# A change to a kernel

A Trainium2 kernel in Tile for eight cores. Each change is traced through the code before it is run; then its result is given, and at the end why.

## The inputs

From the reference program:

~~~python
D_MODEL = 1024
BATCH = 1
SEQ = 256
DEPTH = 2
HEAD_DIM = 64
D_MIX = D_MODEL
N_HEADS_TOTAL = D_MIX // HEAD_DIM
N_HEADS_DIL = N_HEADS_TOTAL // 2
N_LRU_BLOCKS = N_HEADS_TOTAL // 4
N_HEADS_SB = N_HEADS_TOTAL // 4
W_DIL = N_HEADS_DIL * HEAD_DIM
W_LRU = N_LRU_BLOCKS * HEAD_DIM
W_SB = N_HEADS_SB * HEAD_DIM
D_IN = 4 * W_DIL + 2 * W_LRU + 4 * W_SB
ROPE_DIM = HEAD_DIM // 4
ROPE_THETA = 500000.0
DILATED_PATTERNS = ((128, 1), (512, 4), (2048, 16))
CONV_WIDTH = 4
LRU_C = 8.0
Q_BLOCK = 128
EPS = 1e-6
kernel_name = 'hybrid_dilated_rglru_stickbreaking'
_drawn_inputs = setup_float32
def setup_float32(seed: int = 0) -> dict:
    key = jax.random.key(0)
    ks = jax.random.split(key, 13)
    f32 = jnp.float32
    x = jax.random.normal(ks[0], (BATCH, SEQ, D_MODEL), f32)
    norm_gain = 1.0 + 0.02 * jax.random.normal(ks[1], (DEPTH, D_MODEL), f32)
    w_in = jax.random.normal(ks[2], (DEPTH, D_MODEL, D_IN), f32) * D_MODEL ** -0.5
    conv_w = jax.random.normal(ks[3], (DEPTH, CONV_WIDTH, W_LRU), f32) * CONV_WIDTH ** -0.5
    conv_b = 0.01 * jax.random.normal(ks[4], (DEPTH, W_LRU), f32)
    gate_a_w = jax.random.normal(ks[5], (DEPTH, N_LRU_BLOCKS, HEAD_DIM, HEAD_DIM), f32) * HEAD_DIM ** -0.5
    gate_a_b = 0.01 * jax.random.normal(ks[6], (DEPTH, N_LRU_BLOCKS, HEAD_DIM), f32)
    gate_x_w = jax.random.normal(ks[7], (DEPTH, N_LRU_BLOCKS, HEAD_DIM, HEAD_DIM), f32) * HEAD_DIM ** -0.5
    gate_x_b = 0.01 * jax.random.normal(ks[8], (DEPTH, N_LRU_BLOCKS, HEAD_DIM), f32)
    u = jax.random.uniform(ks[9], (DEPTH, W_LRU), f32, minval=0.9, maxval=0.999)
    a0 = u ** (1.0 / LRU_C)
    lru_lambda = jnp.log(a0) - jnp.log1p(-a0)
    w_out = jax.random.normal(ks[10], (DEPTH, D_MIX, D_MODEL), f32) * D_MIX ** -0.5
    final_gain = 1.0 + 0.02 * jax.random.normal(ks[11], (D_MODEL,), f32)
    return {'x': x, 'norm_gain': norm_gain, 'w_in': w_in, 'conv_w': conv_w, 'conv_b': conv_b,
            'gate_a_w': gate_a_w, 'gate_a_b': gate_a_b, 'gate_x_w': gate_x_w, 'gate_x_b': gate_x_b,
            'lru_lambda': lru_lambda, 'w_out': w_out, 'final_gain': final_gain}
def setup_float32(seed=0):
    import zlib
    import numpy as np
    out = dict(_drawn_inputs(seed))
    spreads = {}
    factors = {'norm_gain': 4.688,
     'conv_b': 3.54,
     'gate_a_b': 29.979,
     'gate_x_b': 26.581,
     'final_gain': 8.008}
    for name, (base, spread) in spreads.items():
        noise = np.random.default_rng([zlib.crc32(name.encode()), seed]).standard_normal(out[name].shape)
        drawn = base * np.exp(spread * noise) if base else spread * noise
        out[name] = __import__('jax').numpy.asarray(drawn.astype(out[name].dtype))
    for name, factor in factors.items():
        out[name] = (out[name] * factor).astype(out[name].dtype)
    return out
def setup_inputs():
    return {k: jnp.asarray(v).astype(jnp.bfloat16) for k, v in setup_float32(0).items()}
~~~

## The kernel

This version passes the check below. Lines that stand in the diff are not repeated here, as marked.

~~~python
import numpy as np
import ml_dtypes
from concourse import mybir
import concourse.bass as bass
BF = mybir.dt.bfloat16
F32 = mybir.dt.float32
HF = mybir.dt.float16
# ... lines 8 to 16 stand in the diff
GROUPS = [list(range(8))]
def input_shard_spec():
    return {
        "w_out": (None, None, CORES),
        "conv_w": (None, None, PAIR),
        "conv_b": (None, PAIR),
        "gate_a_w": (None, PAIR, None, "hbm"),
        "gate_a_b": (None, PAIR, "hbm"),
        "gate_x_w": (None, PAIR, None, "hbm"),
        "gate_x_b": (None, PAIR, "hbm"),
        "lru_lambda": (None, CORES),
        "final_gain": (CORES,),
    }
def _tables():
    bf = ml_dtypes.bfloat16
    q = np.arange(128)[:, None]
    k = np.arange(128)[None, :]
    def logc(delta):
        c = ((delta >= 0) & (delta <= 128)).astype(np.float64)
# ... lines 36 to 47 stand in the diff
    s = 8.0 ** -0.5
    c16 = np.concatenate([np.cos(ang), np.cos(ang)], 0) * s
    s16 = np.concatenate([-np.sin(ang), np.sin(ang)], 0) * s
    rope = np.concatenate([c16, s16], 0).astype(np.float32)
    sel = np.zeros((8, 64, 32))
    for r in range(8):
        for j in range(32):
            sel[r, (r % 2) * 32 + j, j] = 1.0
    return cb, rope, sel.astype(bf)
def flat(ap):
    return ap.rearrange("p a b -> p (a b)")
def kernel(tc, ins, outs):
    nc = tc.nc
    out = outs[0]
    x_d, w_d, wo_d = ins["x"], ins["w_in"], ins["w_out"]
    cb_np, rope_np, sel_np = _tables()
    cb_d = nc.inline_tensor(cb_np, name="cb")
    rope_d = nc.inline_tensor(rope_np, name="rope")
# ... lines 66 to 145 stand in the diff
        epst = tl([128, 1], F32, "epst")
        V.memset(epst[:], EPS)
        xl = [tl([65, 259], HF, f"xl{l}") for l in range(2)]
        wc = [tl([65, 4, 96], BF, f"wc{l}") for l in range(2)]
        for l in range(2):
            V.memset(w[l][:, :, L0 + 80:L0 + 96], 0.0)
            V.memset(w[l][:, :, L0 + 112:L0 + 128], 0.0)
# ... lines 153 to 192 stand in the diff
            for j in range(4):
                V.tensor_scalar(wc[l][0:64, j, :], gw[:, l, :], cwf[:, l, j:j + 1], None, ALU.mult)
            bp = pt([1, 96], "m")
# ... lines 196 to 210 stand in the diff
        sqo = tl([128, 256], BF, "sqo")
        ssp = tl([128, 2], F32, "ssp")
        ssall = tl([128, 8, 2], F32, "ssall")
        hown = tl([128, 256], BF, "hown")
# ... lines 215 to 382 stand in the diff
                finall = tl([128, 8, 130], F32, "finall")
                fss = fin[:, 128:130]
# ... lines 385 to 394 stand in the diff
                with tc.collective(replica_groups=GROUPS, shared_outs=[finall[:]], sems=1) as cc:
                    inc = cc.remote_dma_broadcast_einops(finall[:], fin[:], remote_sem=cc.sems[0], repeat="R p f -> S p R f")
                    cc.wait_inc(cc.sems[0], inc, acquire=[finall[:]])
                fr = tl([128, 2], F32, "fr")
                V.tensor_reduce(fr[:], finall[:, :, 128:130].rearrange("p r t -> p t r"), AX.X, ALU.add)
                S.activation(fr[:], fr[:], AF.Ln, scale=1.0 / 1024, bias=epst[:])
                S.activation(fr[:], fr[:], AF.Exp, scale=-0.5)
                ot = tl([128, 2, 1024], BF, "ot")
                for t in range(2):
                    V.tensor_scalar(ot[:, t, :].rearrange("p (r c) -> p r c", r=8), finall[:, :, t * 64:(t + 1) * 64].bitcast(BF), fr[:, t:t + 1], None, ALU.mult)
                    eng = nc.sync if t == 0 else nc.scalar
                    eng.dma_start(out=out[0, t * 128:(t + 1) * 128, :], in_=ot[:, t, :])
~~~

## The check

Each version is built for the chip and then run in the instruction-level simulator with its race detector on. The run must end, and the outputs must be finite and agree with the reference within bounds. A version can fail by a data race, a semaphore race, a deadlock, NaN or inf, wrong values, a read of memory that it has not written, or a refusal by the build. The simulator fills memory that was never written with NaN and refuses most reads of bytes that still belong to an earlier tile. Tile gives a tile its slot at its first write; tiles of one tag take their slots in the order in which the code first writes them, while other ready work may be reordered; a deadlock over slots is found when the kernel is built.

## Change 1, to the kernel above

~~~diff
--- before.py
+++ after.py
@@ -8,9 +8,10 @@
 AF = mybir.ActivationFunctionType
 ALU = mybir.AluOpType
 AX = mybir.AxisListType
+ET = mybir.EngineType
 NEG = -30000.0
 EPS = 1e-6
-BIG = 1e19
+LOW = -43.0
 A0, B0, L0, G0, V0, NC = 0, 128, 256, 384, 512, 608
 CORES = ("core_a", "core_b", "hbm")
 PAIR = ("core_a", "core_b")
@@ -36,12 +37,8 @@
         c += (delta >= 0) & (delta % 4 == 0)
         c += (delta >= 0) & (delta % 16 == 0)
         v = np.where(c > 0, np.log(np.maximum(c, 1)), NEG)
-        hi = v.astype(bf)
-        lo = np.where(c > 0, v - hi.astype(np.float64), 0.0).astype(bf)
-        return hi, lo
-    h0, l0 = logc(q - k)
-    h1, l1 = logc(128 + q - k)
-    cb = np.stack([h0, h1, h0, l0, l1, l0], axis=1).astype(bf)
+        return v
+    cb = np.stack([logc(q - k), logc(128 + q - k), logc(q - k)], axis=1).astype(np.float16)
     pos = np.arange(256, dtype=np.float64)
     inv = 500000.0 ** (-np.arange(0, 16, 2, dtype=np.float64) / 16)
     ang = inv[:, None] * pos[None, :]
@@ -66,80 +63,92 @@
     sel_d = nc.inline_tensor(sel_np, name="sel")
     V, S, P, T = nc.vector, nc.scalar, nc.gpsimd, nc.tensor
     with tc.sbuf_pool(name="sb", bufs=1) as sb, tc.psum_pool(name="ps", bufs=1) as ps, \
-            nc.allow_non_contiguous_dma(reason="small parameter loads"):
+            nc.allow_non_contiguous_dma(reason="small parameter loads"), \
+            tc.manual_schedule(engines={ET.PE, ET.Activation, ET.DVE, ET.SP}):
         def tl(shape, dt, name):
             return sb.tile(shape, dt, name=name)
         def pt(shape, tag, dt=F32):
             return ps.tile(shape, dt, tag=tag, name=tag)
         xn = tl([128, 2, 1024], BF, "xn")
-        for t in range(2):
-            nc.sync.dma_start(out=xn[:, t, :], in_=x_d[0, t * 128:(t + 1) * 128, :])
-        pid = nc.sync.partition_id()
-        pair = pid >> 1
         ng = tl([8, 128], BF, "ng")
         gw = tl([64, 2, 96], BF, "gw")
         gbr = tl([1, 2, 64], BF, "gbr")
         cw = tl([64, 2, 4], BF, "cw")
         cvb = tl([64, 2], BF, "cvb")
         lam = tl([32, 2], BF, "lam")
-        q_ = nc.scalar
-        q_.dma_start(out=ng[:], in_=ins["norm_gain"][0, :].rearrange("(k p) -> k p", p=128))
-        q_.dma_start(out=lam[:], in_=ins["lru_lambda"][:, :].rearrange("l c -> c l"))
-        q_.dma_start(out=cw[:], in_=ins["conv_w"][:, :, :].rearrange("l w c -> c l w"))
-        q_.dma_start(out=gw[:, :, 0:32], in_=ins["gate_a_w"][:, 0, :, :].rearrange("l i o -> i l o"))
-        q_.dma_start(out=gw[:, :, 32:64], in_=ins["gate_x_w"][:, 0, :, :].rearrange("l i o -> i l o"))
+        for t in range(2):
+            nc.scalar.dma_start(out=xn[:, t, :], in_=x_d[0, t * 128:(t + 1) * 128, :])
         S.preload_act_table_set("natural_log_exp_and_others")
+        nc.scalar.dma_start(out=gw[:, :, 0:32], in_=ins["gate_a_w"][:, 0, :, :].rearrange("l i o -> i l o"))
+        nc.scalar.dma_start(out=gw[:, :, 32:64], in_=ins["gate_x_w"][:, 0, :, :].rearrange("l i o -> i l o"))
+        nc.sync.dma_start(out=ng[:], in_=ins["norm_gain"][0, :].rearrange("(k p) -> k p", p=128))
+        pid = nc.sync.partition_id()
+        pair = pid >> 1
         w = [tl([128, 8, NC], BF, f"w{l}") for l in range(2)]
         wo = [tl([128, 8, 128], BF, f"wo{l}") for l in range(2)]
         def wload(l, c0, n, src):
             nc.sync.dma_start(
                 out=w[l][:, :, c0:c0 + n],
                 in_=w_d[l].rearrange("(k p) e -> p k e", p=128)[:, :, bass.ds(src, n)])
-        xs_nat = tl([128, 2, 128], BF, "xs_nat")
-        hgb = tl([128, 1], BF, "hgb")
-        for l in range(2):
+        def wload_first(l):
             wload(l, L0, 64, pair * 64 + 2048)
+            wload(l, G0, 64, pid * 64 + 1536)
+            wload(l, G0 + 64, 32, pid * 32 + 2304)
+            wload(l, G0 + 96, 32, pid * 32 + 3328)
+        def wload_q(l):
             wload(l, A0, 64, pid * 64)
             wload(l, A0 + 64, 64, pair * 64 + 2560)
+        def wload_kv(l):
             wload(l, B0, 64, pid * 64 + 512)
-            if l == 0:
-                nc.sync.dma_start(out=gw[:, 0, 64:96], in_=sel_d[bass.ds(pid, 1), :, :].rearrange("a i o -> i (a o)"))
             wload(l, B0 + 64, 64, pair * 64 + 2816)
             wload(l, V0 + 64, 32, pid * 32 + 3072)
             wload(l, V0, 64, pid * 64 + 1024)
-            wload(l, G0 + 64, 32, pid * 32 + 2304)
-            wload(l, G0 + 96, 32, pid * 32 + 3328)
-            wload(l, G0, 64, pid * 64 + 1536)
-            if l == 0:
-                nc.sync.dma_start(out=xs_nat[:], in_=x_d[0].rearrange("(t p) d -> p t d", p=128)[:, :, bass.ds(pid * 128, 128)])
-                nc.sync.dma_start(out=hgb[:], in_=ins["norm_gain"][1, bass.ds(pid * 128, 128)].rearrange("(p a) -> p a", a=1))
+        def woload(l):
             nc.sync.dma_start(out=wo[l][0:64, :, :], in_=wo_d[l, 0:512, :].rearrange("(r p) e -> p r e", p=64))
             nc.sync.dma_start(out=wo[l][64:96, :, :], in_=wo_d[l, 512:768, :].rearrange("(r p) e -> p r e", p=32))
             nc.sync.dma_start(out=wo[l][96:128, :, :], in_=wo_d[l, 768:1024, :].rearrange("(r p) e -> p r e", p=32))
-        gen = tl([128, 6, 128], BF, "gen")
+        xs_nat = tl([128, 2, 128], BF, "xs_nat")
+        hgb = tl([128, 1], BF, "hgb")
+        wload_first(0)
+        nc.sync.dma_start(out=gw[:, 0, 64:96], in_=sel_d[bass.ds(pid, 1), :, :].rearrange("a i o -> i (a o)"))
+        wload_q(0)
+        wload_kv(0)
+        nc.sync.dma_start(out=xs_nat[:], in_=x_d[0].rearrange("(t p) d -> p t d", p=128)[:, :, bass.ds(pid * 128, 128)])
+        nc.sync.dma_start(out=hgb[:], in_=ins["norm_gain"][1, bass.ds(pid * 128, 128)].rearrange("(p a) -> p a", a=1))
+        woload(0)
+        wload_first(1)
+        wload_q(1)
+        zer = tl([128, 256], HF, "zer")
+        V.memset(zer[:], 0.0)
+        gen = tl([128, 8, 128], HF, "gen")
         V.memset(gen[:, 0, :], 0.0)
         P.affine_select(out=gen[:, 0, :], in_=gen[:, 0, :], pattern=[[-1, 128]], base=0, channel_multiplier=1, compare_op=ALU.not_equal, fill=1.0)
         rope = tl([128, 2, 256], F32, "rope")
         V.memset(rope[:, 0, :], 8.0 ** -0.5)
         V.memset(rope[:, 1, :], 0.0)
+        P.dma_start(out=cw[:], in_=ins["conv_w"][:, :, :].rearrange("l w c -> c l w"))
+        P.dma_start(out=gbr[:, :, 0:32], in_=ins["gate_a_b"][:, 0, :].unsqueeze(0))
+        P.dma_start(out=gbr[:, :, 32:64], in_=ins["gate_x_b"][:, 0, :].unsqueeze(0))
+        P.dma_start(out=cvb[:], in_=ins["conv_b"][:, :].rearrange("l c -> c l"))
+        P.dma_start(out=lam[:], in_=ins["lru_lambda"][:, :].rearrange("l c -> c l"))
         P.dma_start(out=rope[0:16, 0, :], in_=rope_d[0:16, :])
         P.dma_start(out=rope[64:80, 1, :], in_=rope_d[16:32, :])
         P.dma_start(out=rope[96:112, 1, :], in_=rope_d[16:32, :])
-        P.dma_start(out=gbr[:, :, 0:32], in_=ins["gate_a_b"][:, 0, :].unsqueeze(0))
-        P.dma_start(out=gbr[:, :, 32:64], in_=ins["gate_x_b"][:, 0, :].unsqueeze(0))
-        P.dma_start(out=cvb[:], in_=ins["conv_b"][:, :].rearrange("l c -> c l"))
-        cb = tl([128, 6, 128], BF, "cbt")
+        cb = tl([128, 3, 128], HF, "cbt")
         P.dma_start(out=cb[:], in_=cb_d[:, :, :])
-        fg = tl([128, 128], BF, "fg")
-        P.dma_start(out=fg[:], in_=ins["final_gain"][:].partition_broadcast(128))
         V.memset(gen[:, 1:4, :], 0.0)
         for i in (1, 3):
             P.affine_select(out=gen[:, i, :], in_=gen[:, i, :], pattern=[[1, 128]], base=0, channel_multiplier=-1, compare_op=ALU.is_gt, fill=NEG)
         V.memset(gen[:, 4, :], -1.0)
-        P.affine_select(out=gen[:, 4, :], in_=gen[:, 4, :], pattern=[[-1, 128]], base=0, channel_multiplier=1, compare_op=ALU.is_gt, fill=0.0)
+        P.affine_select(out=gen[:, 4, :], in_=gen[:, 4, :], pattern=[[-1, 128]], base=0, channel_multiplier=1, compare_op=ALU.is_ge, fill=0.0)
         V.memset(gen[:, 5, :], -1.0)
+        V.memset(gen[:, 6:8, :], 0.0)
+        shc = flat(gen[:, 6:8, :])
+        P.affine_select(out=shc, in_=shc, pattern=[[-1, 256]], base=1, channel_multiplier=1, compare_op=ALU.not_equal, fill=1.0)
         ident, zmask, tri, mones = gen[:, 0, :], gen[:, 1:4, :], gen[:, 4, :], gen[:, 5, :]
-        onesr = tl([128, 128], BF, "onesr")
+        fg = tl([128, 128], BF, "fg")
+        P.dma_start(out=fg[:], in_=ins["final_gain"][:].partition_broadcast(128))
+        onesr = tl([128, 128], HF, "onesr")
         V.memset(onesr[:], 1.0)
         onec = tl([128, 1], BF, "onec")
         V.memset(onec[:], 1.0 / 1024)
@@ -153,40 +162,47 @@
             V.memset(xl[l][0:64, 0:3], 0.0)
             V.memset(xl[l][64:65, :], 1.0)
             V.memset(wc[l][64:65, :, :], 0.0)
-        ngp = pt([128, 8], "m", BF)
-        T.transpose(ngp[:], ng[:], gen[0:8, 0, 0:8])
-        ngT = tl([128, 8], F32, "ngT")
-        V.tensor_copy(ngT[:], ngp[:])
-        ss = tl([128, 2], F32, "ss")
+        dmy = pt([128, 256], "D")
+        def dummy(n):
+            for _ in range(n):
+                T.matmul(dmy[:], zer[:, 0:128], zer[:], start=True, stop=True)
+        dummy(20)
+        cwf = tl([64, 2, 4], F32, "cwf")
+        hgain = tl([128, 1], F32, "hgain")
+        lamf = tl([32, 2], F32, "lamf")
+        le = tl([32, 2], F32, "le")
+        lsl = tl([32, 2], F32, "lsl")
+        ss = tl([128, 3], F32, "ss")
         junk = tl([128, 1024], BF, "junk")
         junk2 = tl([128, 1024], BF, "junk2")
         S.activation(junk[:], xn[:, 0, :], AF.Square, accum_out=ss[:, 0:1])
-        V.scalar_tensor_tensor(junk2[:], xn[:, 1, :], 1.0, xn[:, 1, :], ALU.mult, ALU.mult, accum_out=ss[:, 1:2])
+        V.scalar_tensor_tensor(junk2[:, 0:512], xn[:, 1, 0:512], 1.0, xn[:, 1, 0:512], ALU.mult, ALU.mult, accum_out=ss[:, 1:2])
+        S.activation(junk2[:, 512:1024], xn[:, 1, 512:1024], AF.Square, accum_out=ss[:, 2:3])
+        ngp = pt([128, 8], "m")
+        ngT = tl([128, 8], F32, "ngT")
+        T.matmul(ngp[:], ng[:], gen[0:8, 0, 0:8], start=True, stop=True)
+        V.tensor_copy(ngT[:], ngp[:])
+        V.tensor_tensor(ss[:, 1:2], ss[:, 1:2], ss[:, 2:3], ALU.add)
         rs = tl([128, 2], F32, "rs")
         dr = tl([128, 2, 128], HF, "dr")
-        S.activation(rs[:], ss[:], AF.Ln, scale=1.0 / 1024, bias=epst[:])
+        S.activation(rs[:], ss[:, 0:2], AF.Ln, scale=1.0 / 1024, bias=epst[:])
         S.activation(rs[:], rs[:], AF.Exp, scale=-0.5)
         for t in range(2):
             V.tensor_scalar(dr[:, t, :], ident, rs[:, t:t + 1], None, ALU.mult)
+        dummy(4)
         hT = tl([128, 8, 256], HF, "hT")
-        for k in range(8):
-            tp = pt([128, 256], ("tp0", "tp1", "G", "Z")[k % 4])
+        def trans(k):
+            tp = pt([128, 256], ("tp1", "Z", "B", "A")[k % 4])
             for t in range(2):
                 T.matmul(tp[:, t * 128:(t + 1) * 128], xn[:, t, k * 128:(k + 1) * 128], dr[:, t, :], start=(t == 0), stop=(t == 1))
             if k % 2 == 0:
                 V.tensor_scalar(hT[:, k, :], tp[:], ngT[:, k:k + 1], None, ALU.mult)
             else:
                 S.mul(hT[:, k, :], tp[:], ngT[:, k:k + 1])
-        cwf = tl([64, 2, 4], F32, "cwf")
-        hgain = tl([128, 1], F32, "hgain")
-        lamf = tl([32, 2], F32, "lamf")
-        le = tl([32, 2], F32, "le")
-        lsl = tl([32, 2], F32, "lsl")
-        def prep_rot(l):
-            for c in (A0, B0):
-                dst = L0 + (64 if c == A0 else 96)
-                P.tensor_copy(w[l][:, :, dst:dst + 8], w[l][:, :, c + 8:c + 16])
-                P.tensor_copy(w[l][:, :, dst + 8:dst + 16], w[l][:, :, c:c + 8])
+        def prep_rot(l, c):
+            dst = L0 + (64 if c == A0 else 96)
+            P.tensor_copy(w[l][:, :, dst:dst + 8], w[l][:, :, c + 8:c + 16])
+            P.tensor_copy(w[l][:, :, dst + 8:dst + 16], w[l][:, :, c:c + 8])
         def prep_conv(l):
             if l == 1:
                 V.tensor_copy(gw[:, 1, 64:96], gw[:, 0, 64:96])
@@ -196,15 +212,8 @@
             T.matmul(bp[:], cvb[:, l:l + 1], gw[:, l, :], start=True, stop=True)
             V.tensor_tensor(wc[l][64:65, 3, 0:64], bp[:, 0:64], gbr[:, l, :], ALU.add)
             V.tensor_copy(wc[l][64:65, 3, 64:96], bp[:, 64:96])
-        prep_rot(0)
-        V.tensor_copy(cwf[:], cw[:])
-        prep_conv(0)
-        V.tensor_copy(lamf[:], lam[:])
-        S.activation(le[:], lamf[:], AF.Abs)
-        S.activation(le[:], le[:], AF.Exp, scale=-1.0)
-        S.activation(le[:], le[:], AF.Ln, bias=1.0)
-        V.tensor_scalar(lamf[:], lamf[:], 0.0, 8.0, ALU.min, ALU.mult)
-        V.scalar_tensor_tensor(lsl[:], le[:], -8.0, lamf[:], ALU.mult, ALU.add)
+        prep_rot(0, A0)
+        prep_rot(0, B0)
         yall = [tl([128, 8, 256], HF, f"yall{l}") for l in range(2)]
         hall = tl([128, 8, 256], BF, "hall")
         hg = tl([128, 256], BF, "hg")
@@ -215,168 +224,205 @@
         for l in range(2):
             W = w[l]
             h = hT if l == 0 else hall
+            def mm(p, c0, n, k):
+                T.matmul(p, W[:, k, c0:c0 + n], h[:, k, :], start=(k == 0), stop=(k == 7))
             def projT(tag, c0, n):
                 p = pt([128, 256], tag)
                 for k in range(8):
-                    T.matmul(p[0:n, :], W[:, k, c0:c0 + n], h[:, k, :], start=(k == 0), stop=(k == 7))
+                    mm(p[0:n, :], c0, n, k)
                 return p
-            pL = projT("L", L0, 128)
-            pA = projT("A", A0, 128)
+            gs = tl([128, 256], F32, f"gs{l}")
+            eg = tl([128, 256], F32, f"eg{l}")
+            sg = tl([128, 256], F32, f"sg{l}")
+            eri = tl([64, 256], F32, f"eri{l}")
             Cr, Sr, rbc, rtok = rope[:, 0, :], rope[:, 1, :], None, None
-            if l == 1:
+            if l == 0:
+                pX = pt([64, 256], "L")
+                pG = pt([128, 256], "G")
+                for k in range(4):
+                    trans(k)
+                for k in range(8):
+                    mm(pX[:], L0, 64, k)
+                    if k < 4:
+                        trans(k + 4)
+                S.copy(xl[l][0:64, 3:259], pX[:])
+                V.tensor_copy(cwf[:], cw[:])
+                prep_conv(0)
+                for k in range(8):
+                    mm(pG[:], G0, 128, k)
+                S.copy(gs[:], pG[:])
+                V.tensor_copy(lamf[:], lam[:])
+                S.activation(le[:], lamf[:], AF.Abs)
+                S.activation(le[:], le[:], AF.Exp, scale=-1.0)
+                S.activation(le[:], le[:], AF.Ln, bias=1.0)
+                V.tensor_scalar(lamf[:], lamf[:], 0.0, 8.0, ALU.min, ALU.mult)
+                V.scalar_tensor_tensor(lsl[:], le[:], -8.0, lamf[:], ALU.mult, ALU.add)
+            else:
+                pL = projT("L", L0, 128)
+                pG = projT("G", G0, 128)
                 ssr = tl([128, 2], F32, "ssr")
                 V.tensor_reduce(ssr[:], ssall[:].rearrange("p r t -> p t r"), AX.X, ALU.add)
                 rtok = tl([128, 2], F32, "rtok")
                 S.activation(rtok[:], ssr[:], AF.Ln, bias=epst[:])
                 S.activation(rtok[:], rtok[:], AF.Exp, scale=-0.5)
                 dr2 = tl([128, 2, 128], HF, "dr2")
-                rp = pt([128, 256], "m")
+                rp = pt([128, 256], "Z")
                 for t in range(2):
                     V.tensor_scalar(dr2[:, t, :], ident, rtok[:, t:t + 1], None, ALU.mult)
                     T.matmul(rp[:, t * 128:(t + 1) * 128], onesr[:], dr2[:, t, :], start=(t == 0), stop=(t == 1))
                 rbc = tl([128, 256], F32, "rbc")
                 S.copy(rbc[:], rp[:])
                 crt = tl([128, 2, 256], F32, "crt")
+                V.tensor_tensor(xl[l][0:64, 3:259], pL[0:64, :], rbc[0:64, :], ALU.mult)
+                V.tensor_tensor(gs[:], pG[:], rbc[:], ALU.mult)
                 V.tensor_tensor(crt[:, 0, :], rope[:, 0, :], rp[:], ALU.mult)
                 P.tensor_tensor(crt[:, 1, :], rope[:, 1, :], rbc[:], ALU.mult)
                 Cr, Sr = crt[:, 0, :], crt[:, 1, :]
-            if l == 0:
-                S.copy(xl[l][0:64, 3:259], pL[0:64, :])
-            else:
-                V.tensor_tensor(xl[l][0:64, 3:259], pL[0:64, :], rbc[0:64, :], ALU.mult)
-            pB = projT("B", B0, 128)
+            V.tensor_scalar(eg[:], gs[:], LOW, None, ALU.max)
+            S.activation(eg[:], eg[:], AF.Exp, scale=-1.0)
             pg = pt([96, 256], "m")
             for j in range(4):
                 T.matmul(pg[:], wc[l][:, j, :], xl[l][:, j:j + 256], start=(j == 0), stop=(j == 3))
+            V.tensor_scalar(eri[:], pg[0:64, :], LOW, None, ALU.max)
+            S.activation(eri[:], eri[:], AF.Exp, scale=-1.0)
+            pA = projT("A", A0, 128)
+            S.activation(eg[:], eg[:], AF.Ln, bias=1.0)
+            S.activation(eri[:], eri[:], AF.Ln, bias=1.0)
+            S.activation(eri[:], eri[:], AF.Exp, scale=-1.0)
+            qT = tl([128, 256], HF, f"qT{l}")
+            kT = tl([128, 256], HF, f"kT{l}")
+            V.tensor_tensor(qT[:], pA[:], Cr, ALU.mult)
+            pB = projT("B", B0, 128)
+            if l == 0:
+                pR = pt([128, 256], "tp1")
+                for k in range(8):
+                    mm(pR[64:128, :], L0 + 64, 64, k)
+            else:
+                pR = pL
+            la = tl([128, 4, 256], F32, f"la{l}")
+            a, ix, m, hl = (la[64:96, i, :] for i in range(4))
+            S.activation(a, eri[0:32, :], AF.Exp, scale=lsl[:, l:l + 1])
+            S.activation(eg[:], eg[:], AF.Exp, scale=-1.0)
+            P.tensor_tensor(sg[:], gs[:], eg[:], ALU.mult)
+            tqk = tl([32, 2, 256], HF, f"tqk{l}")
+            V.tensor_tensor(tqk[:, 0, :], pR[64:96, :], Sr[64:96, :], ALU.mult)
+            V.tensor_tensor(tqk[:, 1, :], pR[96:128, :], Sr[96:128, :], ALU.mult)
+            V.tensor_tensor(kT[:], pB[:], Cr, ALU.mult)
+            pZ = pt([128, 3, 128], "Z")
+            T.matmul(flat(pZ[:]), ident, flat(zmask), start=True, stop=False)
+            pS = pt([128, 3, 128], "A")
+            T.matmul(flat(pS[:]), ident, flat(cb[:]), start=True, stop=False)
+            pW = pt([128, 3, 128], "L")
+            T.matmul(flat(pW[:]), ident, flat(zmask), start=True, stop=False)
+            T.matmul(flat(pZ[:, 0:2, :]), kT[64:128, 0:128], qT[64:128, :], start=False, stop=False)
+            T.matmul(pZ[:, 2, :], kT[64:128, 128:256], qT[64:128, 128:256], start=False, stop=True)
+            ez = tl([128, 3, 128], F32, f"ez{l}")
+            V.tensor_scalar(ez[:], pZ[:], -LOW, None, ALU.min)
+            S.activation(ez[:], ez[:], AF.Exp)
+            V.tensor_tensor(qT[0:32, :], qT[0:32, :], tqk[:, 0, :], ALU.add)
+            V.tensor_tensor(kT[0:32, :], kT[0:32, :], tqk[:, 1, :], ALU.add)
+            T.matmul(pS[:, 0, :], qT[0:64, 0:128], kT[0:64, 0:128], start=False, stop=False)
+            T.matmul(flat(pS[:, 1:3, :]), qT[0:64, 128:256], kT[0:64, :], start=False, stop=True)
+            V.scalar_tensor_tensor(m, a, 0.99999994, a, ALU.min, ALU.mult)
+            S.activation(m, m, AF.Ln, scale=-1.0, bias=1.0)
+            S.activation(ez[:], ez[:], AF.Ln, bias=1.0)
             pv = pt([128, 2, 96], "tp1")
             for t in range(2):
                 for k in range(8):
                     T.matmul(pv[:, t, :], h[:, k, t * 128:(t + 1) * 128], W[:, k, V0:V0 + 96], start=(k == 0), stop=(k == 7))
             v = tl([128, 2, 96], HF, f"v{l}")
-            qT = tl([128, 256], HF, f"qT{l}")
-            kT = tl([128, 256], HF, f"kT{l}")
-            V.tensor_tensor(qT[:], pA[:], Cr, ALU.mult)
-            tqk = tl([32, 2, 256], HF, f"tqk{l}")
-            V.tensor_tensor(tqk[:, 0, :], pL[64:96, :], Sr[64:96, :], ALU.mult)
-            V.tensor_tensor(tqk[:, 1, :], pL[96:128, :], Sr[96:128, :], ALU.mult)
-            V.tensor_tensor(kT[:], pB[:], Cr, ALU.mult)
-            pZ = pt([128, 3, 128], "Z")
-            T.matmul(flat(pZ[:]), ident, flat(zmask), start=True, stop=False)
-            T.matmul(flat(pZ[:, 0:2, :]), kT[64:128, 0:128], qT[64:128, :], start=False, stop=False)
-            T.matmul(pZ[:, 2, :], kT[64:128, 128:256], qT[64:128, 128:256], start=False, stop=True)
-            V.tensor_tensor(qT[0:32, :], qT[0:32, :], tqk[:, 0, :], ALU.add)
-            V.tensor_tensor(kT[0:32, :], kT[0:32, :], tqk[:, 1, :], ALU.add)
-            pS = pt([128, 3, 128], "A")
-            T.matmul(flat(pS[:]), ident, flat(cb[:, 0:3, :]), start=True, stop=False)
-            T.matmul(flat(pS[:]), ident, flat(cb[:, 3:6, :]), start=False, stop=False)
-            T.matmul(pS[:, 0, :], qT[0:64, 0:128], kT[0:64, 0:128], start=False, stop=False)
-            T.matmul(flat(pS[:, 1:3, :]), qT[0:64, 128:256], kT[0:64, :], start=False, stop=True)
-            pG = projT("G", G0, 128)
-            eri = tl([64, 256], F32, f"eri{l}")
-            S.activation(eri[:], pg[0:64, :], AF.Exp, scale=-1.0)
-            V.tensor_scalar(eri[:], eri[:], BIG, None, ALU.min)
-            S.activation(eri[:], eri[:], AF.Ln, bias=1.0)
-            S.activation(eri[:], eri[:], AF.Exp, scale=-1.0)
-            la = tl([128, 4, 256], F32, f"la{l}")
-            a, ix, m, hl = (la[64:96, i, :] for i in range(4))
-            zc = tl([128, 3, 128], F32, f"zc{l}")
-            zl = tl([128, 3, 128], F32, f"zl{l}")
-            V.tensor_scalar(zc[:], pZ[:], 43.0, None, ALU.min)
-            S.activation(zl[:], zc[:], AF.Exp)
             nm = tl([128, 2], F32, f"nm{l}")
             V.tensor_reduce(nm[:, 0:1], pS[:, 0, :], AX.X, ALU.max, negate=True)
             V.tensor_reduce(nm[:, 1:2], flat(pS[:, 1:3, :]), AX.X, ALU.max, negate=True)
-            S.activation(zl[:], zl[:], AF.Ln, bias=1.0)
             pe = tl([128, 3, 128], HF, f"pe{l}")
             sm = tl([128, 2], F32, f"sm{l}")
+            S.activation(m, m, AF.Exp, scale=0.5)
             S.activation(pe[:, 0, :], pS[:, 0, :], AF.Exp, bias=nm[:, 0:1], accum_out=sm[:, 0:1])
             S.activation(flat(pe[:, 1:3, :]), flat(pS[:, 1:3, :]), AF.Exp, bias=nm[:, 1:2], accum_out=sm[:, 1:2])
+            V.tensor_tensor(ix, pg[64:96, :], eri[32:64, :], ALU.mult)
+            sp = tl([128, 3, 128], HF, f"sp{l}")
+            V.scalar_tensor_tensor(sp[:], pZ[:], 30000.0, ez[:], ALU.min, ALU.max)
+            T.matmul(flat(pW[:]), tri, flat(sp[:]), start=False, stop=False)
+            T.matmul(pW[:, 1, :], mones, sp[:, 2, :], start=False, stop=True)
+            stick = tl([128, 3, 128], HF, f"stick{l}")
+            S.activation(stick[:], pW[:], AF.Exp)
             for t in range(2):
                 if l == 0:
-                    S.copy(v[:, t, :], pv[:, t, :])
+                    V.tensor_copy(v[:, t, :], pv[:, t, :])
                 else:
-                    S.mul(v[:, t, :], pv[:, t, :], rtok[:, t:t + 1])
-            sp = tl([128, 3, 128], HF, f"sp{l}")
-            V.scalar_tensor_tensor(sp[:], pZ[:], 30000.0, zl[:], ALU.min, ALU.max)
-            lsg = tl([128, 3, 128], HF, f"lsg{l}")
-            P.tensor_tensor(lsg[:], zc[:], zl[:], ALU.subtract)
-            pW = pt([128, 3, 128], "L")
-            T.matmul(pW[:, 2, :], tri, sp[:, 2, :], start=True, stop=False)
-            T.matmul(flat(pW[:, 0:2, :]), tri, flat(sp[:, 0:2, :]), start=False, stop=False)
-            T.matmul(pW[:, 1, :], mones, sp[:, 2, :], start=False, stop=False)
-            T.matmul(flat(pW[:]), ident, flat(lsg[:]), start=False, stop=True)
-            ws = tl([128, 3, 128], HF, f"ws{l}")
-            S.activation(ws[:], pW[:], AF.Exp)
-            S.activation(a, eri[0:32, :], AF.Exp, scale=lsl[:, l:l + 1])
-            V.tensor_tensor(ix, pg[64:96, :], eri[32:64, :], ALU.mult)
-            V.scalar_tensor_tensor(m, a, 0.99999994, a, ALU.min, ALU.mult)
-            S.activation(m, m, AF.Ln, scale=-1.0, bias=1.0)
-            S.activation(m, m, AF.Exp, scale=0.5)
+                    V.tensor_scalar(v[:, t, :], pv[:, t, :], rtok[:, t:t + 1], None, ALU.mult)
+            pd = pt([128, 2, 32], "tp1")
+            T.matmul(pd[:, 0, :], shc[:, 0:128], v[:, 0, 64:96], start=True, stop=False)
+            T.matmul(pd[:, 1, :], shc[:, 128:256], v[:, 0, 64:96], start=False, stop=False)
+            T.matmul(pd[:, 1, :], shc[:, 0:128], v[:, 1, 64:96], start=False, stop=True)
+            dv = tl([128, 2, 32], HF, f"dv{l}")
+            V.tensor_tensor(dv[:], pd[:], v[:, :, 64:96], ALU.subtract)
+            V.tensor_tensor(ix, ix, m, ALU.mult)
             rsm = tl([128, 2], F32, f"rsm{l}")
             dg = tl([128, 2, 128], HF, f"dg{l}")
-            pPT = pt([128, 3, 128], "tp1")
+            V.reciprocal(rsm[:], sm[:])
+            for t in range(2):
+                V.tensor_scalar(dg[:, t, :], ident, rsm[:, t:t + 1], None, ALU.mult)
+            pPT = pt([128, 3, 128], "B")
             pT = tl([128, 3, 128], HF, f"pT{l}")
-            for t in range(2):
-                V.reciprocal(rsm[:, t:t + 1], sm[:, t:t + 1])
-                V.tensor_scalar(dg[:, t, :], ident, rsm[:, t:t + 1], None, ALU.mult)
             for b in range(3):
                 T.matmul(pPT[:, b, :], pe[:, b, :], dg[:, min(b, 1), :], start=True, stop=True)
-            V.tensor_copy(pT[:], pPT[:])
-            py = pt([64, 256], "B")
-            T.matmul(py[:, 0:128], v[:, 0, 0:64], pT[:, 0, :], start=True, stop=True)
-            T.matmul(py[:, 128:256], v[:, 0, 0:64], pT[:, 1, :], start=True, stop=False)
+            S.copy(pT[:], pPT[:])
+            y = tl([128, 256], HF, f"y{l}")
+            V.tensor_tensor_scan(hl, a, ix, 0.0, ALU.mult, ALU.add)
+            V.tensor_tensor(y[64:96, :], hl, sg[64:96, :], ALU.mult)
+            pys = pt([32, 256], "Z")
+            T.matmul(pys[:], v[:, 0, 64:96], shc, start=True, stop=False)
+            T.matmul(pys[:, 128:256], v[:, 1, 64:96], shc[:, 0:128], start=False, stop=False)
+            T.matmul(pys[:], dv[:, 0, :], flat(stick[:, 0:2, :]), start=False, stop=False)
+            T.matmul(pys[:, 128:256], dv[:, 1, :], stick[:, 2, :], start=False, stop=True)
+            py = pt([64, 256], "tp1")
+            T.matmul(py[:], v[:, 0, 0:64], flat(pT[:, 0:2, :]), start=True, stop=False)
             T.matmul(py[:, 128:256], v[:, 1, 0:64], pT[:, 2, :], start=False, stop=True)
-            eg = tl([128, 256], F32, f"eg{l}")
-            sg = tl([128, 256], F32, f"sg{l}")
-            gs = pG
-            if l == 1:
-                gs = tl([128, 256], F32, "gs")
-                V.tensor_tensor(gs[:], pG[:], rbc[:], ALU.mult)
-            S.activation(eg[:], gs[:], AF.Exp, scale=-1.0)
-            V.tensor_scalar(eg[:], eg[:], BIG, None, ALU.min)
-            S.activation(eg[:], eg[:], AF.Ln, bias=1.0)
-            S.activation(eg[:], eg[:], AF.Exp, scale=-1.0)
-            V.tensor_tensor(sg[:], gs[:], eg[:], ALU.mult)
-            V.tensor_tensor(ix, ix, m, ALU.mult)
-            V.tensor_tensor_scan(hl, a, ix, 0.0, ALU.mult, ALU.add)
-            pys = pt([32, 256], "tp0")
-            T.matmul(pys[:, 0:128], v[:, 0, 64:96], ws[:, 0, :], start=True, stop=True)
-            T.matmul(pys[:, 128:256], v[:, 0, 64:96], ws[:, 1, :], start=True, stop=False)
-            T.matmul(pys[:, 128:256], v[:, 1, 64:96], ws[:, 2, :], start=False, stop=True)
-            y = tl([128, 256], HF, f"y{l}")
+            V.tensor_tensor(y[96:128, :], pys[:], sg[96:128, :], ALU.mult)
             V.tensor_tensor(y[0:64, :], py[:], sg[0:64, :], ALU.mult)
-            V.tensor_tensor(y[64:96, :], hl, sg[64:96, :], ALU.mult)
-            V.tensor_tensor(y[96:128, :], pys[:], sg[96:128, :], ALU.mult)
-            if l == 0:
-                prep_rot(1)
-                prep_conv(1)
-                V.tensor_copy(hgain[:], hgb[:])
             Y = yall[l]
-            pieces = ((0, 96), (96, 128))
-            with tc.collective(replica_groups=GROUPS, shared_outs=[Y[:]], sems=2) as cc:
+            pieces = ((64, 96), (96, 128), (0, 64))
+            with tc.collective(replica_groups=GROUPS, shared_outs=[Y[:]], sems=3) as cc:
                 incs = [cc.remote_dma_broadcast_einops(Y[p0:p1], y[p0:p1, :], remote_sem=cc.sems[i], repeat="R p f -> S p R f")
                         for i, (p0, p1) in enumerate(pieces)]
                 for i, (p0, p1) in enumerate(pieces):
                     cc.wait_inc(cc.sems[i], incs[i], acquire=[Y[p0:p1]])
             if l == 0:
+                V.memset(w[1][:, 0, B0:B0 + 1], 0.0)
+                V.memset(w[1][:, 0, B0 + 64:B0 + 65], 0.0)
+                V.memset(w[1][:, 0, V0:V0 + 1], 0.0)
+                V.memset(w[1][:, 0, V0 + 64:V0 + 65], 0.0)
+                wload_kv(1)
+                prep_conv(1)
+                V.tensor_copy(hgain[:], hgb[:])
+                prep_rot(1, A0)
+                prep_rot(1, B0)
                 po = pt([128, 256], "A")
                 for t in range(2):
                     T.matmul(po[:, t * 128:(t + 1) * 128], xs_nat[:, t, :], ident, start=(t == 0), stop=False)
-                for p0, p1 in pieces:
+                dummy(8)
+                for i, (p0, p1) in enumerate(pieces):
                     for r in range(8):
-                        T.matmul(po[:], wo[0][p0:p1, r, :], Y[p0:p1, r, :], start=False, stop=(r == 7 and p1 == 128))
-                V.tensor_scalar(hg[:], po[:], hgain[:], None, ALU.mult)
+                        T.matmul(po[:], wo[0][p0:p1, r, :], Y[p0:p1, r, :], start=False, stop=(r == 7 and i == 2))
                 S.activation(sqo[:], po[:], AF.Square)
-                V.tensor_copy(hown[:], po[:])
+                for t in range(2):
+                    c = slice(t * 128, t * 128 + 128)
+                    V.tensor_scalar(hg[:, c], po[:, c], hgain[:], None, ALU.mult)
                 pss = pt([128, 2], "B")
                 for t in range(2):
                     T.matmul(pss[:, t:t + 1], sqo[:, t * 128:(t + 1) * 128], onec[:], start=(t == 0), stop=(t == 1))
                 V.tensor_copy(ssp[:], pss[:])
+                V.tensor_copy(hown[:], po[:])
+                dummy(12)
                 with tc.collective(replica_groups=GROUPS, shared_outs=[hall[:], ssall[:]], sems=2) as cc:
-                    inc = cc.remote_dma_broadcast_einops(hall[:], hg[:], remote_sem=cc.sems[0], repeat="R p f -> S p R f")
+                    inc = cc.remote_dma_broadcast_einops(hall[:, :, 0:128], hg[:, 0:128], remote_sem=cc.sems[0], repeat="R p f -> S p R f")
                     inc2 = cc.remote_dma_broadcast_einops(ssall[:], ssp[:], remote_sem=cc.sems[1], repeat="R p f -> S p R f")
+                    inc += cc.remote_dma_broadcast_einops(hall[:, :, 128:256], hg[:, 128:256], remote_sem=cc.sems[0], repeat="R p f -> S p R f")
+                    cc.wait_inc(cc.sems[1], inc2, acquire=[ssall[:]])
                     cc.wait_inc(cc.sems[0], inc, acquire=[hall[:]])
-                    cc.wait_inc(cc.sems[1], inc2, acquire=[ssall[:]])
+                V.memset(wo[1][:, 0, 0:1], 0.0)
+                woload(1)
             else:
                 fin = tl([128, 130], F32, "fin")
                 finb = fin[:, 0:128].bitcast(BF)
@@ -385,10 +431,11 @@
                 po = [pt([128, 128], "AG"[t]) for t in range(2)]
                 for t in range(2):
                     T.matmul(po[t][:], hown[:, t * 128:(t + 1) * 128], ident, start=True, stop=False)
-                for p0, p1 in pieces:
+                dummy(8)
+                for i, (p0, p1) in enumerate(pieces):
                     for t in range(2):
                         for r in range(8):
-                            T.matmul(po[t][:], Y[p0:p1, r, t * 128:(t + 1) * 128], wo[1][p0:p1, r, :], start=False, stop=(r == 7 and p1 == 128))
+                            T.matmul(po[t][:], Y[p0:p1, r, t * 128:(t + 1) * 128], wo[1][p0:p1, r, :], start=False, stop=(r == 7 and i == 2))
                 for t in range(2):
                     S.activation(junk[:, 0:128], po[t][:], AF.Square, accum_out=fss[:, t:t + 1])
                     V.tensor_tensor(finb[:, t * 128:(t + 1) * 128], po[t][:], fg[:], ALU.mult)
~~~

### Trace

1. The diff, hunk by hunk.
 - Constants: `ET` is added, and `LOW = -43.0` replaces `BIG`.
 - Tables: `cb` becomes three fp16 blocks in place of six bf16 ones.
 - Loads: `manual_schedule` covers PE, Activation, DVE and SP. Loads are regrouped, and `gen` becomes fp16 `[128,8,128]` with a shift matrix `shc`.
 - Start: dummy matmuls go to tag `D`, the square sum is split over `ss[:,0:3]`, and `trans` uses tags `tp1,Z,B,A`.
 - Body: projections are reordered and the sigmoids clamped before `Exp`. The stick-breaking product is telescoped through `dv` and `stick`, and `py` is merged.
 - Collectives: `pieces = ((64, 96), (96, 128), (0, 64))` with three semaphores. The `hall` broadcast is split in two, and late weight loads follow dummy memsets.
 - Final projection: the same three pieces go into tags `A` and `G`.

2. Tables. Does fp16 hold `NEG`? -30000 is 1875 times 16, which is exact, and log counts up to about 1.1 lose at most about 5e-4. `cb[:]` has blocks q-k, 128+q-k and q-k, matching `pS[:,0]` and `pS[:,1:3]`. Closed.

3. PSUM tags. The printed tags are D, m, tp1, Z, B, A, L and G: eight banks at `bufs=1`, of which no tile exceeds one (384 fp32 is 1536 bytes). Is there a slot cycle now that PE order is fixed?
 - Layer 0: `trans(4)` reuses `tp1` after `V.tensor_scalar` reads `trans(0)`, and `mm(pX,4)` comes after `trans(4)`. `pW` takes L after `S.copy` has read `pX`. `pv` takes `tp1` after both `tqk` reads of `pR`.
 - `pS` takes A after the `qT` multiply. On V, `ez` waits for `pZ`, whose PE predecessors need `qT` and `kT` (and in layer 1 `tqk`), all earlier on V. The `qT` and `kT` additions come later and feed only `pS`.
 - `pd` waits for `pv` to be read by the `v` copies, `py` waits for `dv`, `pPT` takes B after `kT`, and `pys` takes Z after `sp`.
 - Layer 1: `rp` takes Z after `pys` is read, and `pW` takes L after `pL`'s last read in `tqk`.
 Each wait points to earlier code, so no cycle is found.

4. First-layer inputs.
 - `ss[:,1:2]` gets columns 0:512 of `xn[:,1]` and `ss[:,2:3]` the rest. They are added before `rs` reads `ss[:, 0:2]`.
 - `ngp` is now an fp32 matmul of `ng` with `gen[0:8,0,0:8]`, eight rows of the identity: a correct transpose.
 - `pR[64:128]` alone is written in layer 0, and only 64:96 and 96:128 are read. `xl` takes `pX`, 64 rows.
 Closed.

5. Sigmoids. `eg = max(gs,-43)`, so `Exp(-eg)` is at most e^43, about 4.7e18, below the old clamp of 1e19. `Ln(1+·)` and `Exp(-·)` then give the sigmoid. `P.tensor_tensor(sg[:], gs[:], eg[:], ALU.mult)` has SBUF operands only, legal for GpSimd. Closed.

6. Stick-breaking. Is telescoping correct?
 - `shc` has value 1+p-j, filled with 1 where that is zero, so j=p+1. `pd[:,0]` is v[j-1] with row 0 zero. `pd[:,1]` row 0 is v[127], through `shc[:,128:256]`.
 - `pd[:,0]` has `start=True`, clearing the bank's bits. The first `pd[:,1]` matmul overwrites and the second accumulates, as the Trainium skill's PSUM page states for a bank shared by disjoint columns.
 - `tri` with `is_ge` holds -1 for p>=j, so `stick[k]` is S_k, the product over j>=k of (1-sigmoid), and `zmask` makes it zero for k>=q.
 - The weight is S_{k+1}-S_k. The sum is v_{q-1} + Σ_{k<q} S_k(v_{k-1}-v_k).
 - `pys` adds v·`shc` and dv·`stick`. At q=0 both are zero; at q=128 the first term is v[127].
 Correct. `py` starts all 256 columns and then accumulates 128:256: also correct.

7. Vector inputs in different quadrants? `y[64:96]` reads `hl` and `sg` both at 64, the `qT` addition has both at 0, and `ix` reads one PSUM and one SBUF operand. Closed.

8. Late loads. `V.memset(w[1][:, 0, B0:B0 + 1], 0.0)` and its siblings touch bytes that the following DMAs overwrite: tracked write-after-write. `prep_rot(1, B0)` and layer 1 read later. V0 to V0+96 is 512 to 608, ending at `NC`. `woload(1)` rewrites `wo[1]` before its first read. Closed.

9. Semaphores. `inc +=` sums two `hall` broadcasts on `sems[0]`, with a single wait for the total, so no partial count lets the wait pass. `ssall` has `sems[1]` alone. `Y` uses one semaphore per piece. No ambiguity between increments is seen.

10. The pieces as matmul row tiles. Old: 0:96 has K=96, which spans more than a 64-row tile, then 96:128 with K=32. New in layer 0, all into `po`, tag A:
 - i=0, r=0..7: `wo[0][64:96, r, :]`, K=32 starting at row 64;
 - i=1, r=0..7: `wo[0][96:128, r, :]`, K=32 starting at row 96;
 - i=2, r=0..7: `wo[0][0:64, r, :]`, K=64 starting at row 0.
 Each writes `po[:]`, 128 partitions × 256 fp32 columns, one bank. The seam is i=0, r=7 followed at once by i=1, r=0: same 32-row tiling, different row tiles, same bank and quadrants.

11. Does PE queue order close that seam? The Trainium skill's PSUM page states that different row tiles cannot access the same bank at the same time and that software must synchronize them. It reports a collision, from four fp32 columns up, for row tiles of one tiling mode; here there are 256. The TensorE page says matmuls on distinct row groups run concurrently, starting about 4 ns apart. In-order completion does not prevent that overlap.

12. Does another line close it? The i=1 matmuls need `acquire=[Y[p0:p1]]` of `sems[1]`, but that waits for arriving data, not for the previous matmul. If both pieces have landed, nothing separates the two. Tile gives two TensorE instructions queue order only and does not protect row tiles sharing a bank. No engine instruction stands between them, and `dummy(8)` is before the loop. The suspicion stays open.

13. Other places with the same shape.
 - `pZ`: `ident` is K=128, then both `kT[64:128]` matmuls use one row tile.
 - `pS`: K=128, then `qT[0:64]` twice, in a different bank from `pZ`.
 - The i=1 to i=2 seam mixes 32-row and 64-row tiles: also disjoint rows, but not one mode.
 - Layer 1: piece 0 ends with t=1 in G and piece 1 begins with t=0 in A, so eight matmuls lie between the two writes of A; they are still ordered only by the queue.

14. Weighing. Arithmetic, slots, loads and semaphores close. The one fault is the layer 0 seam: unsynchronized writes from row tiles 64 and 96 into bank A. The old 0:96 piece did not form two same-mode row tiles, so its passing does not settle this. The uncertainty is whether the detector models row-tile concurrency. The forecast is a PSUM bank conflict reported as a data race at the seam in layer 0's output projection.

Verdict before the run: it fails with a data race (chance of passing: 42 in 100).

### Result

The version failed with a data race.

~~~text
concourse.bass_interp.WorkerRaceCondition: Worker process crashed during simulation: 1 (exit code 1), 2 (exit code 1), 7 (exit code 1), 8 (exit code 1)
Worker 1 raised bass_rust.PsumBankConflict: PSUM bank conflict (core 0): PE WRITE(A_497) and the earlier PE WRITE(A_497) both use PSUM bank 7, partitions 0-31, and nothing orders them: the earlier instruction is PE instruction #284 and engine PE is only synchronized with PE instructions through #246. PSUM collision: two Tensor Engine matmuls from different row tiles (stationary operands at SBUF partitions 64 and 96, tiling mode 32x128) write the same PSUM bank quadrant (partitions 0-127 and 0-127) without ordering. The PE array runs different row tiles of one tiling mode concurrently; on trn2  [cut]
Prior Instruction I-515 :  PE Matmult out=[dt.float32@A_497_set:[[256, 128], [1, 256]]] in=[dt.float16@yall0_253_set+132864:[[2048, 32], [1, 256]], dt.bfloat16@wo0_119_set+66432:[[1024, 32], [1, 128]]] start_tensor_calc=False stop_tensor_calc=False tile_size=(32, 128) tile_position=(64, 0) ldweights=False  layer=timed_kernel
Current Instruction I-516 :  PE Matmult wait:S[DMAHOSTGEN2_88]>=16 out=[dt.float32@A_497_set:[[256, 128], [1, 256]]] in=[dt.float16@yall0_253_set+196608:[[2048, 32], [1, 256]], dt.bfloat16@wo0_119_set+98304:[[1024, 32], [1, 128]]] start_tensor_calc=False stop_tensor_calc=False tile_size=(32, 128) tile_position=(96, 0) ldweights=False  layer=timed_kernel
Prior Instruction Traceback:
File "kernel.py", line 407, in kernel
T.matmul(po[:], wo[0][p0:p1, r, :], Y[p0:p1, r, :], start=False, stop=(r == 7 and i == 2))
Current Instruction Traceback:
File "kernel.py", line 407, in tile_own_c58c405b86
~~~

## Trying a fix

Step 10 found it: instructions #284 (I-515, rows 64) and I-516 (rows 96) both write `A_497`, bank 7, in mode 32x128. Layer 1's pieces repeat the slip in tags `A` and `G`. The contraction needs groups without two row tiles of one mode; the three sends may stay.

~~~diff
--- before.py
+++ after.py
@@ -384,4 +384,5 @@
             Y = yall[l]
             pieces = ((64, 96), (96, 128), (0, 64))
+            rows = ((96, 128), (0, 96))
             with tc.collective(replica_groups=GROUPS, shared_outs=[Y[:]], sems=3) as cc:
                 incs = [cc.remote_dma_broadcast_einops(Y[p0:p1], y[p0:p1, :], remote_sem=cc.sems[i], repeat="R p f -> S p R f")
@@ -403,7 +404,7 @@
                     T.matmul(po[:, t * 128:(t + 1) * 128], xs_nat[:, t, :], ident, start=(t == 0), stop=False)
                 dummy(8)
-                for i, (p0, p1) in enumerate(pieces):
+                for i, (p0, p1) in enumerate(rows):
                     for r in range(8):
-                        T.matmul(po[:], wo[0][p0:p1, r, :], Y[p0:p1, r, :], start=False, stop=(r == 7 and i == 2))
+                        T.matmul(po[:], wo[0][p0:p1, r, :], Y[p0:p1, r, :], start=False, stop=(r == 7 and i == 1))
                 S.activation(sqo[:], po[:], AF.Square)
                 for t in range(2):
@@ -433,8 +434,8 @@
                     T.matmul(po[t][:], hown[:, t * 128:(t + 1) * 128], ident, start=True, stop=False)
                 dummy(8)
-                for i, (p0, p1) in enumerate(pieces):
+                for i, (p0, p1) in enumerate(rows):
                     for t in range(2):
                         for r in range(8):
-                            T.matmul(po[t][:], Y[p0:p1, r, t * 128:(t + 1) * 128], wo[1][p0:p1, r, :], start=False, stop=(r == 7 and i == 2))
+                            T.matmul(po[t][:], Y[p0:p1, r, t * 128:(t + 1) * 128], wo[1][p0:p1, r, :], start=False, stop=(r == 7 and i == 1))
                 for t in range(2):
                     S.activation(junk[:, 0:128], po[t][:], AF.Square, accum_out=fss[:, t:t + 1])
~~~

Rows 96:128 form a 32-row tile and rows 0:96 need the full array, the two shapes that the passing kernel used in the other order. All 128 rows are still summed once, and the 0:96 matmuls wait for two of the three semaphores. The risks are that the detector treats the reversed order of modes differently, and that the run stopped before layer 1's late loads and reordered code showed a second fault. Chance of passing: 76 in 100.

The patched version passed the check.

The run confirms that rows 96:128, then 0:96, pass in both layers; it does not test layer 1's hunk alone, and the patched version was not run on a chip. The patch cures the fault: no two row tiles of one mode write `po`. All three sends stay. It gives up multiplying rows 64:96 before 0:64 has landed, and now rows 96:128 come first. The printed code shows no other place to mend.

## Why change 1 failed

The deciding rule stands in the message and on the PSUM page that step 11 cites: row tiles of one tiling mode run concurrently, and software must order their writes to one bank quadrant. Before the change the contraction used 0:96 and 96:128, a K=96 group and a K=32 group, which are not two tiles of one mode.

A chip would be harmed: the same page reports error 1004 for such a pair at 4 or more fp32 columns.

The trace in hindsight. The cause was reached, by steps 10 to 12. Step 14's "The one fault" leaves out the layer 1 seam that step 13 names. The result settles the doubt in step 14: the detector does model row-tile concurrency. Step 13's layer 1 seam, piece 0 to piece 1 in A, and likewise in G, is likely the same fault; it was not run, since layer 0 stopped first. The patched version removes it through `rows` there too. Step 13's mixed-mode seam, i=1 to i=2, comes after the point where the run stopped, so the result does not judge it. The patched version has a mixed-mode seam of its own, K=32 at row 96 followed by K=96 at row 0, and it passes the check.

To carry over. When a contraction is split into partition pieces that accumulate into one PSUM tile, list each piece's start row and row-tile size: pieces of one tiling mode at different rows can collide where they write the same bank and quadrant and nothing orders one after the other. Neither PE queue order nor a wait for arriving data that does not also cover the earlier matmul gives that order.
